# A change to a kernel

A Trainium2 kernel in raw Bass. Each change is traced through the code before it is run; then its result is given, and at the end why.

## The inputs

From the reference program:

~~~python
D_MODEL = 1024
BATCH = 1
SEQ = 256
DEPTH = 2
N_MIXERS = 2
N_EVEN = (DEPTH + 1) // 2
N_ODD = DEPTH // 2
NORM_EPS = 1e-6
RWKV_HEAD_DIM = 64
RWKV_HEADS = D_MODEL // RWKV_HEAD_DIM
LORA_DECAY = 64
LORA_AAA = 64
LORA_MV = 32
LORA_GATE = 160
LNX_EPS = 64e-5
N_SHIFT_MIX = 6
S5_GROUP = 16
S5_GROUPS = D_MODEL // S5_GROUP
S5_STATE = 64
S5_DT_MIN = 1e-3
S5_DT_MAX = 1e-1
S5_EIG_MAX = -1e-4
D_FF = 2816
N_EXPERTS = 8
TOP_K = 2
D_EXPERT = 3584
MOE_BLOCK = 256
kernel_name = 'rwkv7_s5_moe_hybrid'
~~~

The reference program's inputs, by name, type and shape:

~~~text
x: float32 [1, 256, 1024]
norm_mix: float32 [2, 1024]
norm_ffn: float32 [2, 1024]
final_norm: float32 [1024]
rwkv_mu: float32 [1, 6, 1024]
rwkv_w_rkv: float32 [1, 3, 1024, 1024]
rwkv_w0: float32 [1, 1024]
rwkv_w1: float32 [1, 1024, 64]
rwkv_w2: float32 [1, 64, 1024]
rwkv_a0: float32 [1, 1024]
rwkv_a1: float32 [1, 1024, 64]
rwkv_a2: float32 [1, 64, 1024]
rwkv_g1: float32 [1, 1024, 160]
rwkv_g2: float32 [1, 160, 1024]
rwkv_k_k: float32 [1, 1024]
rwkv_k_a: float32 [1, 1024]
rwkv_r_k: float32 [1, 16, 64]
rwkv_lnx_w: float32 [1, 1024]
rwkv_lnx_b: float32 [1, 1024]
rwkv_w_o: float32 [1, 1024, 1024]
rwkv_v0: float32 [0, 1024]
rwkv_v1: float32 [0, 1024, 32]
rwkv_v2: float32 [0, 32, 1024]
s5_lam_re: float32 [1, 64, 64]
s5_lam_im: float32 [1, 64, 64]
s5_log_step: float32 [1, 64]
s5_b_re: float32 [1, 64, 64, 16]
s5_b_im: float32 [1, 64, 64, 16]
s5_c_re: float32 [1, 64, 16, 64]
s5_c_im: float32 [1, 64, 16, 64]
s5_d: float32 [1, 1024]
s5_w_glu: float32 [1, 1024, 2048]
s5_b_glu: float32 [1, 2048]
ffn_gate: float32 [1, 1024, 2816]
ffn_up: float32 [1, 1024, 2816]
ffn_down: float32 [1, 2816, 1024]
moe_router: float32 [1, 1024, 8]
moe_gate: float32 [1, 8, 1024, 3584]
moe_up: float32 [1, 8, 1024, 3584]
moe_down: float32 [1, 8, 3584, 1024]
~~~

## The kernel

This version passes the check below. Parts that the changes do not touch are left out, as marked.

~~~python
from contextlib import ExitStack
import math
import numpy as np
import concourse.bass as bass
from concourse import mybir
F32 = mybir.dt.float32
I32 = mybir.dt.int32
U32 = mybir.dt.uint32
ALU = mybir.AluOpType
ACT = mybir.ActivationFunctionType
F32R = mybir.dt.float32r
AX_X = mybir.AxisListType.X
P = 128
D = 1024
T = 256
KC = D // P
HEADS, HD = 16, 64
FF, FE, NEXP = 2816, 3584, 8
STATES = 64
CH = 64
NORM_EPS, LNX_EPS = 1e-6, 64e-5
DECAY = math.exp(-0.5)
MAGIC = 1.5 * 2.0 ** 23
TWO_PI = 6.283185
NSQ = 16
NFFN = FF // P
NGLU = 8
# ... lines 28 to 35 stand in the diff
PARAMS = ["mix0", "mix1", "ffn0", "ffn1", "final", "mu0", "mu1", "mu2", "mu3", "mu4", "mu5", "w0", "a0",
          "k_k", "k_a", "r_k", "ln_w", "ln_b", "s5_d", "glu_a", "glu_b"]
C_ID, C_ONE, C_HEAD, C_M2, C_EYE, C_LVL = 0, 128, 256, 384, 512, 576
C_CUM = C_LVL + LEVELS * CH
C_IOTA = C_CUM + 128
C_TOK = C_IOTA + 128
C_E8 = C_TOK + 256
C_RST = C_E8 + 8
C_HSEL = C_RST + 512
C_END = C_HSEL + 128
SUM = slice(32, 32 + HEADS)
def shape_constants():
# ... lines 48 to 50 left out
    own, u = s % CH, np.arange(CH)[None, :]
# ... lines 52 to 68 left out
def build(nc, xT, prm_d, con_d, wsq, wffn, wglu, wmoe, lora1_d, lora2_d, s5p_d, s5b_d, s5c_d, rout_d, out_d):
    with ExitStack() as ctx:
        base = 16512
        usable = 229368
        def at(name, shape, dt, off_kb=None, off=None):
            o = base + (int(off_kb * 1024) if off is None else off)
            n = int(np.prod(shape[1:])) * 4
            assert o + n <= usable, (name, o, n)
            return nc.alloc_sbuf_tensor_at(name, shape, dt, offset=o)
        names = {}
        def S(name):
            if name not in names:
                names[name] = ctx.enter_context(nc.semaphore(name))
            return names[name]
        RING = at("RING", [P, NRING, NARROW], F32, 0)
        FRA = at("FRA", [P, 2, NARROW], F32, 0)
# ... lines 85 to 91 stand in the diff
        PRM = at("PRM", [P, len(PARAMS) * KC], F32, off=80 * 1024 + C_END * 4)
        NT_OFF = 80 * 1024 + C_END * 4 + len(PARAMS) * KC * 4
        NT = at("NT", [P, T], F32, off=NT_OFF)
        ROUT = at("ROUT", [P, KC, 8], F32, off=NT_OFF + T * 4)
# ... lines 96 to 121 left out
        AR = at("AR", [P, KC, 2, 2, 2, CH], F32, r(64))
# ... lines 123 to 133 left out
        LT = [at(f"LT{n}", [P, NG, 8, CH], F32, r(o)) for n, o in enumerate((56, 16))]
        GB = at("GB", [P, 2, KC, CH], F32, r(88))
        SS = at("SS", [P, 3, KC, CH], F32, r(56))
        RGS = at("RGS", [P, KC, 3, CH], F32, r(32))
        YY = at("YY", [P, KC, T], F32, r(16))
# ... lines 139 to 151 stand in the diff
        SQB = at("SQB", [P, KC, T], F32, r(88))
        FSG = at("FSG", [P, 2, T], F32, r(88))
        FHF = at("FHF", [P, 2, T], F32, r(90))
        FHH = at("FHH", [P, 2, T], F32R, r(92))
        FHL = at("FHL", [P, 2, T], F32R, r(94))
# ... lines 157 to 172 stand in the diff
        SELT = at("SELT", [P, T], F32R, r(61))
        MSG = at("MSG", [P, 2, P], F32, r(62))
        MHF = at("MHF", [P, 2, P], F32, r(63))
        XTOK = at("XTOK", [P, 2, D], F32, r(72))
# ... lines 177 to 191 left out
        PS = ctx.enter_context(nc.psum_tensor("PS", [P, 8, 512], F32))
        ident, ones = CON[:, C_ID:C_ID + P], CON[:, C_ONE:C_ONE + P]
        head_ones = CON[:, C_HEAD:C_HEAD + P]
        def prm(name, j=None):
            o = PARAMS.index(name) * KC
            if j is None:
                return PRM[:, o:o + KC].unsqueeze(2).to_broadcast([P, KC, T])
            return PRM[:, o + j:o + j + 1]
        def half(bank, h):
            return PS[:, bank, h * T:(h + 1) * T]
        def flat(ap):
            return ap.rearrange("p a b -> p (a b)")
        def item(n):
            return RING[:, n % NRING, :], S(f"f_in{n % NRING}"), 16 * (n // NRING + 1)
        def glu_in(t):
            if t < NRING:
                return S(f"f_in{t}"), 16 * (len(range(t, NSQ, NRING)) + 1)
            return S(f"fa_in{t - NRING}"), 16 * (NFFN // 2 + 1)
        def expert_in(part, b, n):
# ... lines 211 to 216 stand in the diff
        W_BANK = (6, 0, 1, 2)
        norm_sum = [half(7, 0)] * 3 + [half(7, 0), half(0, 0)]
        halves = (slice(0, KC // 2), slice(KC // 2, KC))
# ... lines 220 to 222 left out
            def link(ins):
                count[0] += 1
                ins.then_inc(S(name), 1)
                eng.wait_ge(S(name), count[0])
            return link
        @block.sync
        def _(sp):
            for n, h in enumerate(halves):
                sp.dma_start(HT[:, h, :], xT[:, h, :]).then_inc(S(f"x_in{n}"), 16)
            sp.dma_start(CON[:, 0:C_M2], con_d[:, 0:C_M2]).then_inc(S("const_in"), 16)
            sp.dma_start(PRM[:, :], prm_d).then_inc(S("const_in"), 16)
            def load(n, src):
                dest, landed, _ = item(n)
                sp.dma_start(dest[:, 0:src.shape[1]], src).then_inc(landed, 16)
            for n in range(NRING):
                load(n, wsq[ORDER[n]])
            sp.dma_start(LORA1[:, :, :], lora1_d).then_inc(S("lora_in"), 16)
            sp.dma_start(LORA2[:, :, :], lora2_d).then_inc(S("lora_in"), 16)
            sp.dma_start(CON[:, C_M2:], con_d[:, C_M2:]).then_inc(S("tables_in"), 16)
            sp.dma_start(ROUT[:, :, :], rout_d).then_inc(S("rout_in"), 16)
            for n in range(NRING, NSQ):
                sp.wait_ge(S("used"), n - NRING + 1)
                load(n, wsq[ORDER[n]])
            for t in range(NFFN):
                if t < 2:
                    sp.wait_ge(S("used"), 15)
                else:
                    sp.wait_ge(S("f_alo"), 2 * (t - 1))
                sp.dma_start(FRA[:, t % 2, :], wffn[t][:, 0:NARROW]).then_inc(S(f"fa_in{t % 2}"), 16)
                if t >= 2:
                    sp.wait_ge(S("f_blo"), t - 1)
                sp.dma_start(FRB[:, t % 2, :], wffn[t][:, NARROW:WIDE]).then_inc(S(f"fb_in{t % 2}"), 16)
            sp.wait_ge(S("used"), NSQ + NFFN)
            for t in range(NGLU):
                sp.dma_start(GLUW[:, t, :], wglu[t]).then_inc(glu_in(t)[0], 16)
            def load_a(b, n, ex):
# ... lines 259 to 266 stand in the diff
            load_a(0, 5, 0)
            sp.wait_ge(S("glu_used"), 2)
# ... lines 269 to 271 left out
            for n in range(NSLOT, FM):
                sp.wait_ge(S("m_alo"), 2 * (n - NSLOT + 1))
                load_a(0, n, 0)
                sp.wait_ge(S("m_blo"), n - NSLOT + 1)
                load_b(0, n, 0)
            def load_block(b, ex):
                for n in range(FM):
                    sp.wait_ge(S("m_alo"), b * (2 * FM) + 2 * (n - NSLOT + 1))
                    load_a(b, n, ex)
                    sp.wait_ge(S("m_blo"), b * FM + n - NSLOT + 1)
# ... lines 282 to 284 left out
            sp.wait_ge(S("meta"), 1)
# ... lines 286 to 293 left out
        def _(act):
# ... lines 295 to 378 left out
            def ffn_hi_a(t, h):
                if h == 0:
                    act.wait_ge(S(f"fa_in{t % 2}"), 16 * (t // 2 + 1))
                cols = slice(h * D, (h + 1) * D)
                act.activation(WHI[:, t % 2, cols], FRA[:, t % 2, cols], ACT.Copy).then_inc(S("f_ahi"), 1)
            def ffn_hi_b(t):
                act.wait_ge(S(f"fb_in{t % 2}"), 16 * (t // 2 + 1))
                act.activation(WHI[:, t % 2, NARROW:WIDE], FRB[:, t % 2, :], ACT.Copy).then_inc(S("f_bhi"), 1)
# ... lines 387 to 389 left out
            act.wait_ge(S("used"), 16)
# ... lines 391 to 394 left out
            for n, h in enumerate(halves):
                act.wait_ge(S("n_out"), 8 + 4 * (n + 1))
                act.activation(flat(FH[:, h, :]), flat(HNF[:, h, :]), ACT.Copy).then_inc(S("f_hi"), 1)
# ... lines 398 to 400 left out
            act.activation(S5T[:, 1, :], S5P[:, 2, :], ACT.Exp).then_inc(S("p_act"), 1)
            act.wait_ge(S("p_dve"), 1)
            act.activation(S5T[:, 4, :], S5T[:, 2, :], ACT.Tanh, scale=0.5).then_inc(S("p_act"), 1)
# ... lines 404 to 409 stand in the diff
                if t + 2 < NFFN:
                    ffn_hi_a(t + 2, 0)
                act.wait_ge(S("f_mul"), t + 1)
                act.activation(FHH[:, t % 2, :], FHF[:, t % 2, :], ACT.Copy).then_inc(S("f_hh"), 1)
                if t + 2 < NFFN:
                    ffn_hi_a(t + 2, 1)
                if t + 1 < NFFN:
# ... lines 417 to 447 stand in the diff
                act.wait_ge(S("h_out"), 6 + t + 1)
                square(3, SQG, slice(t, t + 1))
            def hi_a(b, n, h):
                if h == 0:
                    act.wait_ge(*expert_in("a", b, n))
                cols = slice(h * D, (h + 1) * D)
                act.activation(WHI[:, n % 2, cols], EXA[n % NSLOT][:, cols], ACT.Copy).then_inc(S("m_ahi"), 1)
            def hi_b(b, n, down_done=True):
# ... lines 456 to 458 left out
                act.activation(WHI[:, n % 2, NARROW:WIDE], EXB[n % NSLOT][:, :], ACT.Copy).then_inc(S("m_bhi"), 1)
# ... lines 460 to 464 left out
            for b in range(2):
                act.wait_ge(S("xt_ps"), b + 1)
                act.activation(XTOK[:, b, :], flat(PS[:, 2 * b:2 * b + 2, :]), ACT.Copy).then_inc(S("xt_sb"), 1)
# ... lines 468 to 521 left out
        def _(pe):
            def norm_part(n, sq, part, start, stop, per=1):
                pe.wait_ge(S("sq"), (0, 2, 6, 8, 16)[n] + part + 1)
                for k in range(part * per, part * per + per):
                    mm = pe.matmul(norm_sum[n], ones, sq[:, k, :], start=start and k == 0, stop=stop and k == KC - 1,
                                   skip_group_check=True)
# ... lines 528 to 535 left out
            def products(outs, w, x, ready=None, first=0):
                for h, out in enumerate(outs):
                    for k in range(KC):
                        if ready and h == 0:
                            pe.wait_ge(S(ready), first + k + 1)
                        mm = pe.matmul(out, w[:, h * D + k * P:h * D + (k + 1) * P], x[:, k, :], start=k == 0, stop=k == KC - 1)
                return mm
            def project(m, part, x):
# ... lines 544 to 548 left out
                first = {0: 0, 1: 32, 2: 40}[m]
# ... lines 550 to 744 left out
            def own_outputs(g, odd):
# ... lines 746 to 756 left out
                for jj in range(2):
                    for c2 in range(2):
                        for hh in range(2):
# ... lines 760 to 764 left out
                            mm = pe.matmul(out, PA[g // 2][tok, g % 2, n, 0, :], MB[tok, 1, g, n, :], start=False, stop=c == 0,
                                           skip_group_check=True)
                mm.then_inc(S("own_odd" if odd else "own"), 1)
            def gates(g):
                bank = G_BANK[g]
# ... lines 770 to 775 left out
            def outputs_of_state(c):
# ... lines 777 to 779 left out
                for g in range(NG):
                    for jj in range(2):
                        for hh in range(2):
                            j = 2 * g + jj
                            out = PS[rows[hh], Y_BANK[g], jj * T + c * CH:jj * T + (c + 1) * CH]
                            mm = pe.matmul(out, SS[rows[hh], c - 1, j, :], RGS[rows[hh], j, RG_AT[c], :], start=False, stop=True,
                                           skip_group_check=True)
# ... lines 787 to 868 left out
            def three(out, w, first, xh, xl, k_count, start, stop):
                mm = None
                for k in range(k_count):
                    cols = slice(first + k * P, first + (k + 1) * P)
# ... lines 873 to 886 left out
            def ffn_down(t):
                pe.wait_ge(S("f_blo"), t + 1)
                pe.wait_ge(S("f_hl"), t + 1)
                for n in range(KC):
# ... lines 891 to 954 stand in the diff
            pe.wait_ge(S("n_out"), 32)
            pe.wait_ge(S("rout_in"), 16)
            for b in range(2):
                for k in range(KC):
                    mm = pe.matmul(PS[:, 4, 8 * b:8 * b + 8], HN[:, k, b * P:(b + 1) * P], ROUT[:, k, :],
                                   start=k == 0, stop=k == KC - 1)
                mm.then_inc(S("logits"), 1)
            for b in range(2):
                for k in range(KC):
                    tr = pe.transpose(PS[:, 2 * b + k // 4, k % 4 * P:(k % 4 + 1) * P], HN[:, k, b * P:(b + 1) * P], ident)
                tr.then_inc(S("xt_ps"), 1)
# ... lines 966 to 973 left out
            def gate_up(b, n):
                pe.wait_ge(S("m_alo"), b * (2 * FM) + 2 * n + 2)
                for k in range(KC):
                    cols = slice(k * T, (k + 1) * T)
# ... lines 978 to 986 left out
            def down(b, n):
                pe.wait_ge(S("m_blo"), b * FM + n + 1)
                pe.wait_ge(S("m_hl"), b * FM + n + 1)
                for c in range(2):
                    cols = slice(NARROW + c * 512, NARROW + (c + 1) * 512)
# ... lines 992 to 1002 left out
            def slots_back(b):
                for n in range(2):
                    pe.transpose(PS[:, 7, n * P:(n + 1) * P], SEL[:, n, :], ident)
                for n in range(2):
                    mm = pe.matmul(PS[:, 7, T:T + 1], SEL[:, n, :], GCOL[:, n, :], start=n == 0, stop=n == 1,
                                   skip_group_check=True)
# ... lines 1009 to 1065 left out
        def _(dve):
            link = chain(dve, "dve_chain")
            tt, ts, stt = dve.tensor_tensor, dve.tensor_scalar, dve.scalar_tensor_tensor
# ... lines 1069 to 1140 left out
            for g in range(NG):
                pair = slice(2 * g, 2 * g + 2)
                tokens = lambda x: x[:, pair, :].rearrange(by_chunk, t=CH)
                own = lambda x, odd: x[:, pair, :].rearrange("p u (c e t) -> p u c e t", e=2, t=CH)[:, :, :, odd, :]
# ... lines 1145 to 1171 left out
            for n0 in range(4 * LEVELS):
                l, g = n0 // 4, n0 % 4
                bank = 2 + 2 * (n0 % 3)
# ... lines 1175 to 1227 left out
            def ffn_lo_a(t, h):
                dve.wait_ge(S("f_ahi"), 2 * t + h + 1)
                cols = slice(h * D, (h + 1) * D)
# ... lines 1231 to 1250 left out
            tt(q(8), q(3), q(9), ALU.subtract).then_inc(S("p_dve"), 1)
            def parameters():
                dve.wait_ge(S("p_act"), 2)
                link(ts(q(5), q(4), -1.0, 1.0, ALU.mult, ALU.add))
                link(dve.reciprocal(q(5), q(5)))
                link(stt(q(6), q(4), 2.0, q(5), ALU.mult, ALU.mult))
                link(ts(q(7), q(6), 1.0, None, ALU.add))
                dve.wait_ge(S("p_act"), 4)
                link(stt(q(11), q(10), 2.0, q(10), ALU.mult, ALU.mult))
                link(ts(q(12), q(11), -1.0, 1.0, ALU.mult, ALU.add))
# ... lines 1261 to 1266 stand in the diff
                link(dve.reciprocal(q(16), q(16)))
                link(tt(q(9), q(14), q(0), ALU.mult))
                link(tt(q(17), q(15), lam_im, ALU.mult))
                link(tt(q(9), q(9), q(17), ALU.add))
                link(tt(q(9), q(9), q(16), ALU.mult))
                link(tt(q(15), q(15), q(0), ALU.mult))
# ... lines 1273 to 1295 stand in the diff
                dve.wait_ge(S("f_silu"), t + 1)
                tt(FHF[:, t % 2, :], FSG[:, t % 2, :], half(t % 3, 1), ALU.mult).then_inc(S("f_mul"), 1)
                if t + 2 < NFFN:
                    ffn_lo_a(t + 2, 0)
                dve.wait_ge(S("f_hh"), t + 1)
                tt(FHL[:, t % 2, :], FHF[:, t % 2, :], FHH[:, t % 2, :].bitcast(F32), ALU.subtract).then_inc(S("f_hl"), 1)
                if t + 2 < NFFN:
# ... lines 1303 to 1321 stand in the diff
            dve.wait_ge(S("h_out"), 6)
            norm(2, "mix1", HN[:, :, :])
            def turn_by(n):
                v = n % 2
# ... lines 1326 to 1332 stand in the diff
                v = n % 2
                dve.wait_ge(S("s_lin"), n + 1)
                dve.wait_ge(S("s_ab"), n + 1)
                tt(SA[:, v, 0, :], SA[:, v, 0, :], SB_[:, v, 1, :], ALU.add).then_inc(S("s_rot"), 1)
                tt(SA[:, v, 1, :], SA[:, v, 1, :], SB_[:, v, 0, :], ALU.subtract).then_inc(S("s_rot"), 1)
            def scan(n):
# ... lines 1339 to 1357 stand in the diff
                stt(GHF[:, t % 4, :], half(t % 4, 0), prm("glu_a", t), GSG[:, t % 4, :], ALU.add, ALU.mult).then_inc(S("g_mul"), 1)
                dve.wait_ge(S("g_mul"), t + 1)
                tt(HT[:, t, :], HT[:, t, :], GHF[:, t % 4, :], ALU.add).then_inc(S("h_out"), 1)
            dve.wait_ge(S("h_out"), 6 + NGLU)
            def lo_a(b, n, h):
                dve.wait_ge(S("m_ahi"), b * (2 * FM) + 2 * n + h + 1)
                cols = slice(h * D, (h + 1) * D)
# ... lines 1365 to 1496 left out
        def _(pool):
# ... lines 1498 to 1501 left out
            pool.wait_ge(S("used"), 12)
            for c in range(2):
                tt(DW[:, c], eye, WC[:, :, c + 1].unsqueeze(2).to_broadcast([P, KC, CH]), ALU.mult).then_inc(S("dw"), 1)
            for l in range(LEVELS):
                mask = CON[:, C_LVL + l * CH:C_LVL + (l + 1) * CH].unsqueeze(1).to_broadcast([P, 8, CH])
                for g in range(NG):
# ... lines 1508 to 1510 left out
                    elif l == 2:
                        pool.wait_ge(S("z_ps"), g + 1)
                    elif l > 2:
                        pool.wait_ge(S("y_ps"), 4 * (l - 3) + g + 1)
# ... lines 1515 to 1533 stand in the diff
    g = {k: np.asarray(v) for k, v in inputs.items()}
    col = lambda v: v.reshape(KC, P).T
    vectors = [g["norm_mix"][0], g["norm_mix"][1], g["norm_ffn"][0], g["norm_ffn"][1], g["final_norm"],
               *g["rwkv_mu"][0], g["rwkv_w0"][0], g["rwkv_a0"][0], g["rwkv_k_k"][0], g["rwkv_k_a"][0],
               g["rwkv_r_k"][0].reshape(D), g["rwkv_lnx_w"][0], g["rwkv_lnx_b"][0], g["s5_d"][0],
# ... lines 1539 to 1548 left out
    lora1 = np.concatenate([g["rwkv_w1"][0], g["rwkv_a1"][0], g["rwkv_g1"][0]], axis=1)
    lora2 = np.zeros((P, 3, D), np.float32)
    lora2[0:64, 0], lora2[64:128, 0] = g["rwkv_w2"][0], g["rwkv_a2"][0]
    lora2[:, 1], lora2[0:32, 2] = g["rwkv_g2"][0][0:P], g["rwkv_g2"][0][P:]
# ... lines 1553 to 1564 stand in the diff
        "con": shape_constants(),
        "wsq": rkvo.reshape(NSQ, 2, P, D).transpose(0, 2, 1, 3).reshape(NSQ, P, 2 * D),
        "wffn": ffn_items(g["ffn_gate"][0], g["ffn_up"][0], g["ffn_down"][0]),
        "wglu": np.concatenate([glu[:KC], glu[KC:]], axis=2),
        "wmoe": np.concatenate([expert_items(g["moe_gate"][0, e], g["moe_up"][0, e], g["moe_down"][0, e])
                                for e in range(NEXP)]),
# ... lines 1571 to 1578 stand in the diff
    nc = bacc.Bacc("TRN2", target_bir_lowering=False, num_devices=1)
# ... lines 1580 to 1585 left out
~~~

## The check

Each version is built for the chip and then run in the instruction-level simulator with its race detector on. The run must end, and the outputs must be finite and agree with the reference within bounds. A version can fail by a data race, a semaphore race, a deadlock, NaN or inf, wrong values, a read of memory that it has not written, or a refusal by the build. The simulator fills memory that was never written with NaN and refuses most reads of bytes that still belong to an earlier tile. The race detector takes semaphore waits and drains, with what follows from them, as order. Queue order serves between TensorE's matmuls and transposes, except in the row-tile case below; on another engine it does not order a compute instruction's write after an earlier compute instruction's read, whatever the distance. It also counts as data races, when nothing orders them, two engines on one PSUM bank and 32-partition quadrant, reads included; two matmuls from different row tiles of one tiling mode into one bank and quadrant; and two Pool instructions in which different Q7 cores both read or both write the same 16 partitions, the cores being counted from each operand's start partition. A wait on an engine's compute instruction covers its earlier compute instructions. Most reads of SBUF or PSUM bytes last written under another tensor's name are refused, padding included.

## Change 1, to the kernel above

~~~diff
--- before.py
+++ after.py
@@ -28,8 +28,9 @@
 NRING, NSLOT = 6, 7
 ORDER = (4, 5, 6, 7, 0, 1, 2, 3, *range(8, 16))
 NG = 4
-TURN_AT = (8, 9, 10, 11)
-SINES_AT = (7, 11, 15, 19)
+STEP = 4
+NQ = 4
+CHUNKS = T // STEP
 FM = FE // P
 WIDE, NARROW = 3 * D, 2 * D
 LEVELS = 6
@@ -85,7 +86,6 @@
         FRB = at("FRB", [P, 2, D], F32, 16)
         WHI = at("WHI", [P, 2, WIDE], F32R, 24)
         WLO = at("WLO", [P, 2, WIDE], F32R, 48)
-        DIAG = at("DIAG", [P, KC, P], F32, 0)
         GLUW = at("GLUW", [P, NGLU, NARROW], F32, 8)
         HT = at("HT", [P, KC, T], F32, 72)
         CON = at("CON", [P, C_END], F32, 80)
@@ -139,13 +139,21 @@
         GG = at("GG", [P, KC, T], F32, r(24))
         T1 = at("T1", [P, KC, T], F32, r(40))
         T2 = at("T2", [P, KC, T], F32, r(0))
-        COS = at("COS", [P, 32, T], F32, r(0))
-        SIN = at("SIN", [P, 32, T], F32, r(32))
-        PT = [at(f"PT{n}", [P, D], F32, r(o)) for n, o in enumerate((24, 28, 56, 60))]
+        COS = at("COS", [P, 2 * NQ, T], F32, r(0))
+        SIN = at("SIN", [P, 2 * NQ, T], F32, r(8))
+        BD = [at(f"BD{n}", [P, 2, 32, 16], F32, o) for n, o in enumerate((r(0), r(4), r(8)))]
+        CD = [at(f"CD{n}", [P, 2, 32, 16], F32, r(o)) for n, o in enumerate((96, 100, 104, 108))]
+        BCT = [at(f"BCT{n}", [P, 32, 16], F32, r(o)) for n, o in enumerate((12, 14))]
+        CW = at("CW", [P, STEP + 1, 2, 32, 32], F32, r(16))
+        BK2 = at("BK2", [P, 2, 32, 32], F32, r(56))
+        BK = [CW[:, STEP], CW[:, 0], BK2[:, :, :, :]]
+        MAG = at("MAG", [P, 2 * NQ, T], F32, r(16))
+        BBT = [at(f"BBT{n}", [P, 2, KC, P], F32, r(o)) for n, o in enumerate((80, 104, 96, 56))]
+        TAP = [at(f"TAP{n}", [P, 4, STEP, 32], F32, off=80 * 1024 + o * 4) for n, o in enumerate((C_RST, C_M2))]
+        PQ = at("PQ", [P, NQ, 2, T], F32, 0)
         FH = at("FH", [P, KC, T], F32R, r(64))
         FL = at("FL", [P, KC, T], F32R, r(72))
         HNF = at("HNF", [P, KC, T], F32, r(80))
-        BBT = at("BBT", [P, 2, KC, P], F32, r(80))
         SA = at("SA", [P, 2, 2, T], F32, r(72))
         SB_ = at("SB", [P, 2, 2, T], F32, r(76))
         HN = at("HN", [P, KC, T], F32, r(64))
@@ -157,16 +165,13 @@
         GSG = at("GSG", [P, 4, T], F32, r(88))
         GHF = at("GHF", [P, 4, T], F32, r(92))
         SGS = at("SGS", [P, 2, 2, T], F32, r(88))
-        SPC = at("SPC", [P, 2, 2, T], F32, r(92))
-        SPS = at("SPS", [P, 2, 2, T], F32, r(96))
+        SPC = at("SPC", [P, 2, T], F32, r(92))
+        SPS = at("SPS", [P, 2, T], F32, r(94))
         SQG = at("SQG", [P, KC, T], F32, r(96))
-        BRE = at("BRE", [P, D], F32, r(96))
-        BIM = at("BIM", [P, D], F32, r(100))
-        NCRE = at("NCRE", [P, D], F32, r(100))
-        CRE = at("CRE", [P, D], F32, r(104))
-        CIM = at("CIM", [P, D], F32, r(108))
         S5P = at("S5P", [P, 3, 32], F32, r(112))
-        S5T = at("S5T", [P, 18, 32], F32, off=r(112) * 1024 + 384)
+        S5T = at("S5T", [P, 21, 32], F32, off=r(112) * 1024 + 384)
+        DD = at("DD", [P, KC, 32], F32, off=r(115) * 1024 + 512)
+        E32 = at("E32", [P, 32], F32, off=r(115) * 1024 + 384)
         EXA = [at(f"EXA{n}", [P, NARROW], F32, o) for n, o in enumerate((r(0), r(8), r(16), r(24), r(32), 0, 8))]
         EXB = [at(f"EXB{n}", [P, D], F32, o) for n, o in enumerate((r(40), r(44), r(48), r(52), r(56), 16, 20))]
         SEL = at("SEL", [P, 2, P], F32, r(60))
@@ -211,6 +216,8 @@
             return S(f"m{part}_in{n % NSLOT}"), (b * (FM // NSLOT) + n // NSLOT + 1) * 16
         def after(b, n):
             return (b, n) if n < FM else (b + 1, n - FM)
+        ROUNDS = {4: (0, 0), 5: (0, 2), 6: (None, 0), 8: (1, 0), 9: (1, 2), 10: (2, 0), 11: (2, 2), 12: (3, 0), 13: (3, 2)}
+        TURNED = (0, 6, 10, 14)
         Y_BANK = (4, 0, 1, 2)
         RG_AT = (None, 0, 2, 1)
         G_BANK = (5, 6, 7, 3)
@@ -259,8 +266,7 @@
                 sp.dma_start(EXA[n % NSLOT][:, :], wmoe[ex * FM + n][:, 0:NARROW]).then_inc(expert_in("a", b, n)[0], 16)
             def load_b(b, n, ex):
                 sp.dma_start(EXB[n % NSLOT][:, :], wmoe[ex * FM + n][:, NARROW:WIDE]).then_inc(expert_in("b", b, n)[0], 16)
-            sp.wait_ge(S("s_prod"), 64)
-            sp.wait_ge(S("s_lin"), 32)
+            sp.wait_ge(S("yq_ps"), KC)
             for n in range(5):
                 load_a(0, n, 0)
                 load_b(0, n, 0)
@@ -404,6 +410,55 @@
             act.wait_ge(S("p_dve"), 2)
             act.activation(S5T[:, 10, :], S5T[:, 8, :], ACT.Sin, scale=TWO_PI / 2).then_inc(S("p_act"), 1)
             act.activation(S5T[:, 13, :], S5T[:, 8, :], ACT.Sin, scale=TWO_PI).then_inc(S("p_act"), 1)
+            def expand(dest, src, m, scale=1.0):
+                for h in range(2):
+                    own = slice(h * STATES, (h + 1) * STATES)
+                    act.activation(dest[own, m, :, 16 * h:16 * h + 16], src[own, m, :, :], ACT.Copy, scale=scale)\
+                       .then_inc(S("blk"), 1)
+            def turned_back(k, n):
+                act.wait_ge(S("bt_ps"), TURNED[k] + n + 1)
+                act.activation(flat(BBT[k][:, n // 2, n % 2 * 4:n % 2 * 4 + 4, :]), PS[:, 3, :], ACT.Copy).then_inc(S("bt_sb"), 1)
+            def tap_back(n):
+                act.wait_ge(S("bb"), 10)
+                act.wait_ge(S("bt_ps"), 4 + n + 1)
+                act.activation(TAP[n][:, :, :, :].rearrange("p a b c -> p (a b c)"), PS[:, 3, :], ACT.Copy).then_inc(S("bt_sb"), 1)
+            def between(t):
+                if t in (1, 3, 4, 5):
+                    n = (1, 3, 4, 5).index(t)
+                    if n == 0:
+                        act.wait_ge(S("zero"), 2)
+                        act.wait_ge(S("c_in"), 32)
+                    else:
+                        act.wait_ge(S("bb"), 2 + 2 * n)
+                    expand(CW[:, n], CD[n], 0)
+                    expand(CW[:, n], CD[n], 1, -1.0)
+                if t in (2, 7, 8, 10):
+                    dest, src, ready = {2: (0, 1, 2), 7: (1, 2, 12), 8: (2, 1, 14), 10: (1, 2, 16)}[t]
+                    act.wait_ge(S("bb"), ready)
+                    if t in (7, 8):
+                        act.wait_ge(S("bt_ps"), 6)
+                    elif t == 10:
+                        act.wait_ge(S("bt_ps"), TURNED[1] + 4)
+                    for m in range(2):
+                        expand(BK[dest], BD[src], m)
+                if t == 9:
+                    act.wait_ge(S("bb"), 10)
+                    act.wait_ge(S("bt_ps"), 6)
+                    expand(CW[:, STEP], CD[0], 0)
+                    expand(CW[:, STEP], CD[0], 1, -1.0)
+                if t in ROUNDS:
+                    k, n = ROUNDS[t]
+                    for x in (n, n + 1):
+                        if k is None:
+                            tap_back(x)
+                        else:
+                            turned_back(k, x)
+                if t in (16, 20):
+                    n = (16, 20).index(t)
+                    part = slice(NQ * n, NQ * n + NQ)
+                    act.wait_ge(S("table"), NQ * (n + 1))
+                    for x in (SIN, COS):
+                        act.activation(flat(x[:, part, :]), flat(x[:, part, :]), ACT.Sin, scale=TWO_PI).then_inc(S("trig"), 1)
             for t in range(NFFN):
                 act.wait_ge(S("f_ps"), t + 1)
                 act.activation(FSG[:, t % 2, :], half(t % 3, 0), ACT.Silu).then_inc(S("f_silu"), 1)
@@ -417,31 +472,14 @@
                     if t >= 1:
                         act.wait_ge(S("used"), NSQ + t)
                     ffn_hi_b(t + 1)
-                if t in TURN_AT:
-                    n = TURN_AT.index(t)
-                    act.wait_ge(S("bt_ps"), n + 1)
-                    act.activation(flat(BBT[:, n // 2, n % 2 * 4:n % 2 * 4 + 4, :]), PS[:, 3, :], ACT.Copy).then_inc(S("bt_sb"), 1)
-                if t == TURN_AT[3]:
-                    act.wait_ge(S("c_in"), 32)
-                    act.wait_ge(S("bt_ps"), 4)
-                    act.activation(NCRE[:, :], CRE[:, :], ACT.Copy, scale=-1.0).then_inc(S("c_neg"), 1)
-                    act.activation(CIM[:, :], CIM[:, :], ACT.Copy, scale=-1.0).then_inc(S("c_neg"), 1)
-                if t in SINES_AT:
-                    n = SINES_AT.index(t)
-                    part = slice(8 * n, 8 * n + 8)
-                    act.wait_ge(S("table"), 4 * n + 4)
-                    for x in (SIN, COS):
-                        act.activation(flat(x[:, part, :]), flat(x[:, part, :]), ACT.Sin, scale=TWO_PI).then_inc(S("trig"), 1)
+                between(t)
             for n, h in enumerate(halves):
                 act.wait_ge(S("h_out"), 5 + n)
                 square(2, SQB, h)
             root(2)
-            act.wait_ge(S("used"), NSQ + NFFN)
             for c in range(KC):
-                act.activation(DIAG[:, c, :], ident, ACT.Copy, scale=prm("s5_d", c)).then_inc(S("diag"), 1)
-            for c in range(KC):
-                act.wait_ge(S("yq_ps"), 4 * c + 4)
-                act.activation(HN[:, c, :], PS[:, 4 + c % 2, 0:T], ACT.Gelu_apprx_tanh).then_inc(S("s_y"), 1)
+                act.wait_ge(S("yq_ps"), c + 1)
+                act.activation(HN[:, c, :], half(4 + c // 2, c % 2), ACT.Gelu_apprx_tanh).then_inc(S("s_y"), 1)
             for t in range(NGLU):
                 act.wait_ge(S("glu_used"), t + 1)
                 act.activation(GSG[:, t % 4, :], half(t % 4, 1), ACT.Sigmoid, bias=prm("glu_b", t)).then_inc(S("g_sig"), 1)
@@ -891,64 +929,108 @@
                     mm = three(half(4 + n // 2, n % 2), t % 2, NARROW + n * P, lambda k: FHH[:, t % 2, :],
                                lambda k: FHL[:, t % 2, :], 1, t == 0 and n % 2 == 0, True)
                 mm.then_inc(S("used"), 1)
+            def turn_round(k, n):
+                done = TURNED[k] + n
+                pe.wait_ge(S("blk"), (8, 24, 28, 36)[k])
+                if done > 0:
+                    pe.wait_ge(S("bt_sb"), done)
+                for c in range(4):
+                    first = 4 * (n % 2 * 4 + c)
+                    tr = pe.transpose(PS[:, 3, c * P:(c + 1) * P], flat(BK[(0, 1, 2, 1)[k]][:, n // 2, first:first + 4, :]), ident)
+                tr.then_inc(S("bt_ps"), 1)
+            def tap_round(n):
+                pe.wait_ge(S("blk"), 20)
+                pe.wait_ge(S("bt_sb"), 4 + n)
+                for c in range(4):
+                    for m in range(2):
+                        for q in range(NQ):
+                            j = 4 * (4 * n + c) + q
+                            mm = pe.matmul(PS[32 * q:32 * q + 32, 3, c * P:(c + 1) * P], BK[0][:, m, j, :], CW[:, 0:STEP, m, j, :],
+                                           start=m == 0, stop=m == 1, skip_group_check=True)
+                mm.then_inc(S("bt_ps"), 1)
+            def prepare(t, x):
+                if t in ROUNDS:
+                    k, n = ROUNDS[t]
+                    if k is None:
+                        tap_round(n + x)
+                    else:
+                        turn_round(k, n + x)
             for t in range(NFFN):
                 ffn_gate_up(t)
-                if t in TURN_AT:
-                    n = TURN_AT.index(t)
-                    pe.wait_ge(S("bb"), n // 2 + 1)
-                    if n > 0:
-                        pe.wait_ge(S("bt_sb"), n)
-                    for c in range(4):
-                        cc = n % 2 * 4 + c
-                        tr = pe.transpose(PS[:, 3, c * P:(c + 1) * P], (BRE, BIM)[n // 2][:, cc * P:(cc + 1) * P], ident)
-                    tr.then_inc(S("bt_ps"), 1)
+                prepare(t, 0)
                 if t >= 1:
                     ffn_down(t - 1)
+                prepare(t, 1)
             ffn_down(NFFN - 1)
             pe.wait_ge(S("h_out"), 6)
             norm(2, SQB)
-            def drive(n):
-                c, q = n // 4, n % 4
-                rows = slice(32 * q, 32 * q + 32)
-                if q == 0:
-                    pe.wait_ge(S("n_out"), 16 + c + 1)
-                if n >= 4:
-                    pe.wait_ge(S("s_lin"), n - 3)
-                for m in range(2):
-                    mm = pe.matmul(half(q, m), BBT[rows, m, c, :], HN[rows, c, :], start=True, stop=True,
-                                   tile_position=(32 * q, 0))
-                mm.then_inc(S("bu_ps"), 1)
-            def read_out(n):
-                c, q, v = n // 4, n % 4, n % 2
-                bank = 4 + c % 2
-                rows = slice(32 * q, 32 * q + 32)
-                cols = slice(c * P + 32 * q, c * P + 32 * q + 32)
-                if q == 0:
-                    if c >= 2:
-                        pe.wait_ge(S("s_y"), c - 1)
-                    pe.matmul(PS[:, bank, 0:T], DIAG[:, c, :], HN[:, c, :], start=True, stop=False, skip_group_check=True)
-                pe.wait_ge(S("s_prod"), 2 * n + 2)
-                for m, (w, x) in enumerate(((CRE, SPC[:, v, 0, :]), (NCRE, SPS[:, v, 1, :]),
-                                            (CIM, SPS[:, v, 0, :]), (CIM, SPC[:, v, 1, :]))):
-                    mm = pe.matmul(PS[rows, bank, 0:T], w[:, cols], x, start=False, stop=m == 3, skip_group_check=True)
-                mm.then_inc(S("yq_ps"), 1)
-            pe.wait_ge(S("bt_sb"), 4)
+            by_step = lambda x: x.rearrange("p (n i) -> p n i", i=STEP)
+            strip = lambda q: slice(32 * q, 32 * q + 32)
+            def drive(part):
+                for cc in range(4):
+                    c = 4 * part + cc
+                    if part == 0 or cc == 0:
+                        pe.wait_ge(S("n_out"), 16 + (c + 1 if part == 0 else KC))
+                    for m in range(2):
+                        for i in range(STEP):
+                            for q in range(NQ):
+                                if part == 1 and cc == 0 and m == 0 and i == 0:
+                                    pe.wait_ge(S("s_lin"), q + 1)
+                                first = m * T + cc * CHUNKS
+                                mm = pe.matmul(PS[:, q, first:first + CHUNKS], BBT[STEP - 1 - i][strip(q), m, c, :],
+                                               by_step(HN[strip(q), c, :])[:, :, i], start=i == 0, stop=i == STEP - 1,
+                                               tile_position=(32 * q, 0), skip_group_check=True)
+                                if cc == 3 and m == 1 and i == STEP - 1:
+                                    mm.then_inc(S("bu_ps"), 1)
+            def taps(part):
+                for c in range(4 * part, 4 * part + 4):
+                    for d in range(STEP):
+                        for q in range(NQ):
+                            out = by_step(PS[strip(q), 4 + c // 2, c % 2 * T:(c % 2 + 1) * T])
+                            pe.matmul(out[:, :, d:STEP], TAP[c // 4][strip(q), c % 4, d, :],
+                                      by_step(HN[strip(q), c, :])[:, :, 0:STEP - d], start=c % 2 == 0 and d == 0, stop=False,
+                                      tile_position=(32 * q, 32 * q), skip_group_check=True)
+            def read_out(part):
+                pe.wait_ge(S("s_prod"), 16 * (part + 1))
+                for cc in range(4):
+                    c = 4 * part + cc
+                    for i in range(STEP):
+                        for m in range(2):
+                            for q in range(NQ):
+                                out = by_step(PS[strip(q), 4 + c // 2, c % 2 * T:(c % 2 + 1) * T])
+                                mm = pe.matmul(out[:, 1:CHUNKS, i], CW[:, i + 1, m, 4 * c + q, :],
+                                               PQ[:, q, m, cc * CHUNKS:(cc + 1) * CHUNKS - 1], start=False,
+                                               stop=i == STEP - 1 and m == 1, skip_group_check=True)
+                    mm.then_inc(S("yq_ps"), 1)
+            def glu_part(t, chunks, first):
+                for h in range(2):
+                    for k in chunks:
+                        if t == 0 and h == 0:
+                            pe.wait_ge(S("s_y"), k + 1)
+                        mm = pe.matmul(half(t % 4, h), GLUW[:, t, h * D + k * P:h * D + (k + 1) * P], HN[:, k, :],
+                                       start=first and h == 0 and k == chunks[0], stop=k == KC - 1, skip_group_check=True)
+                return mm
+            pe.wait_ge(S("bt_sb"), 18)
             pe.wait_ge(S("n_var"), 3)
-            for n in range(3):
-                drive(n)
-            pe.wait_ge(S("diag"), KC)
-            pe.wait_ge(S("c_neg"), 2)
-            for n in range(32):
-                if n + 3 < 32:
-                    drive(n + 3)
-                read_out(n)
-            pe.wait_ge(S("s_lin"), 32)
+            drive(0)
+            pe.wait_ge(S("taps"), 2)
+            taps(0)
+            drive(1)
+            taps(1)
+            read_out(0)
+            for t in range(4):
+                pe.wait_ge(*glu_in(t))
+                pe.wait_ge(S("s_lin"), NQ + t + 1)
+                glu_part(t, range(0, 4), True)
+            read_out(1)
             for t in range(NGLU):
-                pe.wait_ge(*glu_in(t))
-                if t >= 4:
+                if t < 4:
+                    mm = glu_part(t, range(4, 8), False)
+                else:
+                    pe.wait_ge(*glu_in(t))
                     pe.wait_ge(S("g_mul"), t - 3)
-                products((half(t % 4, 0), half(t % 4, 1)), GLUW[:, t, :], HN, "s_y" if t == 0 else None)\
-                    .then_inc(S("glu_used"), 1)
+                    mm = glu_part(t, range(8), True)
+                mm.then_inc(S("glu_used"), 1)
                 if t > 0:
                     norm_part(3, SQG, t - 1, t == 1, False)
             norm_part(3, SQG, NGLU - 1, False, True)
@@ -1261,6 +1343,10 @@
                 link(tt(q(14), q(6), q(12), ALU.mult))
                 link(tt(q(14), q(14), q(11), ALU.subtract))
                 link(tt(q(15), q(7), q(13), ALU.mult))
+                link(tt(q(18), q(7), q(12), ALU.mult))
+                link(dve.tensor_copy(q(19), q(15)))
+                link(tt(q(20), q(7), q(7), ALU.mult))
+                link(tt(q(20), q(20), q(20), ALU.mult))
                 link(tt(q(16), q(0), q(0), ALU.mult))
                 link(tt(q(17), lam_im, lam_im, ALU.mult))
                 link(tt(q(16), q(16), q(17), ALU.add))
@@ -1273,23 +1359,68 @@
                 link(tt(q(14), q(14), lam_im, ALU.mult))
                 link(tt(q(15), q(15), q(14), ALU.subtract))
                 link(tt(q(15), q(15), q(16), ALU.mult))
-            tiles = lambda x: x[:, :].rearrange("p (j c) -> p j c", c=32)
-            coef = lambda n: S5T[:, n, :].unsqueeze(2).to_broadcast([P, 32, 32])
+            coef = lambda n: S5T[:, n, :].unsqueeze(2).to_broadcast([P, 32, 16])
+            tok = CON[:, C_TOK + STEP - 1:C_TOK + T:STEP]
+            made = [0]
+            def complex_by(dest, src, c_re, c_im):
+                u, w = BCT
+                for m, op in ((0, ALU.subtract), (1, ALU.add)):
+                    if made[0] > 0:
+                        dve.wait_ge(S("bb"), made[0])
+                    made[0] += 1
+                    tt(u[:, :, :], src[:, m], coef(c_re), ALU.mult)
+                    link(tt(w[:, :, :], src[:, 1 - m], coef(c_im), ALU.mult))
+                    tt(dest[:, m], u[:, :, :], w[:, :, :], op).then_inc(S("bb"), 1)
             def table(n):
-                two = slice(2 * n, 2 * n + 2)
-                tok = CON[:, C_TOK:C_TOK + T]
-                sin, cos = flat(SIN[:, two, :]), flat(COS[:, two, :])
-                for j in range(2 * n, 2 * n + 2):
-                    ts(COS[:, j, :], tok, S5T[:, 8, j:j + 1], MAGIC, ALU.mult, ALU.add).then_inc(S("t_round"), 1)
-                dve.wait_ge(S("t_round"), 2 * n + 2)
+                sin, cos = SIN[:, n, :], COS[:, n, :]
+                tiles = [(slice(cc * CHUNKS, (cc + 1) * CHUNKS), 16 * (n // NQ) + 4 * cc + n % NQ) for cc in range(4)]
+                for own, j in tiles:
+                    ts(COS[:, n, own], tok, S5T[:, 8, j:j + 1], MAGIC, ALU.mult, ALU.add).then_inc(S("t_round"), 1)
+                dve.wait_ge(S("t_round"), 4 * n + 4)
                 link(ts(cos, cos, MAGIC, None, ALU.subtract))
-                for j in range(2 * n, 2 * n + 2):
-                    stt(SIN[:, j, :], tok, S5T[:, 8, j:j + 1], COS[:, j, :], ALU.mult, ALU.subtract).then_inc(S("t_sin"), 1)
-                dve.wait_ge(S("t_sin"), 2 * n + 2)
+                for own, j in tiles:
+                    stt(SIN[:, n, own], tok, S5T[:, 8, j:j + 1], COS[:, n, own], ALU.mult, ALU.subtract).then_inc(S("t_sin"), 1)
+                dve.wait_ge(S("t_sin"), 4 * n + 4)
                 link(ts(cos, sin, 0.25, MAGIC, ALU.add, ALU.add))
                 link(ts(cos, cos, MAGIC, 0.25, ALU.subtract, ALU.subtract))
                 tt(cos, sin, cos, ALU.subtract).then_inc(S("table"), 1)
                 dve.wait_ge(S("table"), n + 1)
+            def prepare(t):
+                if t == 0:
+                    parameters()
+                elif t == 1:
+                    dve.wait_ge(S("b_in"), 32)
+                    complex_by(BD[1], BD[0], 9, 15)
+                elif t < 6:
+                    if t == 2:
+                        dve.wait_ge(S("c_in"), 32)
+                    elif t == 5:
+                        dve.wait_ge(S("blk"), 4)
+                        link(tt(E32[:, :], CON[:, C_EYE:C_EYE + 32], CON[:, C_EYE + 32:C_EYE + 64], ALU.add))
+                        o = PARAMS.index("s5_d") * KC
+                        link(tt(DD[:, :, :], E32[:, :].unsqueeze(1).to_broadcast([P, KC, 32]),
+                                PRM[:, o:o + KC].unsqueeze(2).to_broadcast([P, KC, 32]), ALU.mult))
+                    dve.wait_ge(S("bb"), 2 * t - 2)
+                    complex_by(CD[(t - 1) % 4], CD[t - 2], 18, 19)
+                elif t < 9:
+                    if t > 6:
+                        dve.wait_ge(S("blk"), (8, 24)[t - 7])
+                    dve.wait_ge(S("bb"), 2 * t - 2)
+                    complex_by(BD[1 + (t - 5) % 2], BD[1 + t % 2], 18, 19)
+                elif t == 9:
+                    dve.wait_ge(S("bt_sb"), 6)
+                    for n in range(2):
+                        tt(TAP[n][:, :, 0, :], TAP[n][:, :, 0, :], DD[:, 4 * n:4 * n + 4, :], ALU.add).then_inc(S("taps"), 1)
+                elif 11 <= t < 19:
+                    dve.wait_ge(S("blk"), 36)
+                    table(t - 11)
+                elif t == 19:
+                    dve.wait_ge(S("bt_ps"), 18)
+                    for part in range(2):
+                        own = MAG[:, NQ * part:NQ * part + NQ, :].rearrange("p q (c n) -> p q c n", c=4)
+                        mag = S5T[:, 20, 16 * part:16 * part + 16].rearrange("p (c q) -> p q c", q=NQ)
+                        link(dve.tensor_copy(own, mag.unsqueeze(3).to_broadcast([P, NQ, 4, CHUNKS])))
+                        dve.memset(own[:, :, :, 0], 0.0).then_inc(S("mag"), 1)
             ffn_lo_a(1, 1)
             ffn_lo_b(0)
             for t in range(NFFN):
@@ -1303,19 +1434,7 @@
                     ffn_lo_a(t + 2, 1)
                 if t + 1 < NFFN:
                     ffn_lo_b(t + 1)
-                if t == 0:
-                    parameters()
-                elif t == 1:
-                    dve.wait_ge(S("b_in"), 32)
-                    for x, src, c in ((0, BRE, 9), (1, BIM, 15), (2, BIM, 9), (3, BRE, 15)):
-                        tt(tiles(PT[x]), tiles(src), coef(c), ALU.mult).then_inc(S("bb_part"), 1)
-                elif t == 2:
-                    dve.wait_ge(S("bb_part"), 4)
-                    tt(BRE[:, :], PT[0][:, :], PT[1][:, :], ALU.subtract).then_inc(S("bb"), 1)
-                    tt(BIM[:, :], PT[2][:, :], PT[3][:, :], ALU.add).then_inc(S("bb"), 1)
-                    dve.wait_ge(S("bb"), 2)
-                elif t < 19:
-                    table(t - 3)
+                prepare(t)
             dve.wait_ge(S("used"), NSQ + NFFN)
             for n, h in enumerate(halves):
                 tt(flat(HT[:, h, :]), flat(HT[:, h, :]), flat(PS[:, 4 + 2 * n:6 + 2 * n, :]), ALU.add).then_inc(S("h_out"), 1)
@@ -1326,7 +1445,7 @@
                 dve.wait_ge(S("bu_ps"), n + 1)
                 if n >= 2:
                     dve.wait_ge(S("s_g"), 2 * n - 2)
-                bu = PS[:, n % 4, :].rearrange("p (a t) -> p a t", a=2)
+                bu = PS[:, n % NQ, :].rearrange("p (a t) -> p a t", a=2)
                 for x, trig, done in ((SA, COS, "s_ab"), (SB_, SIN, "s_lin")):
                     tt(x[:, v, :, :], bu, trig[:, n:n + 1, :].to_broadcast([P, 2, T]), ALU.mult).then_inc(S(done), 1)
             def rotate(n):
@@ -1339,19 +1458,18 @@
                 v = n % 2
                 dve.wait_ge(S("s_rot"), 2 * n + 2)
                 if n >= 2:
-                    dve.wait_ge(S("s_prod"), 2 * n - 2)
+                    dve.wait_ge(S("s_prod"), 4 * n - 6)
                 for m in range(2):
-                    dve.tensor_tensor_scan(SGS[:, v, m, :], S5T[:, 7, n:n + 1].to_broadcast([P, T]), SA[:, v, m, :],
-                                           0.0, ALU.mult, ALU.add).then_inc(S("s_g"), 1)
-            dve.wait_ge(S("bt_sb"), 4)
-            dve.wait_ge(S("trig"), 8)
+                    dve.tensor_tensor_scan(SGS[:, v, m, :], MAG[:, n, :], SA[:, v, m, :], 0.0, ALU.mult, ALU.add).then_inc(S("s_g"), 1)
+            dve.wait_ge(S("mag"), 2)
+            dve.wait_ge(S("trig"), 4)
             turn_by(0)
             rotate(0)
-            for n in range(32):
-                if n < 31:
+            for n in range(2 * NQ):
+                if n < 2 * NQ - 1:
                     turn_by(n + 1)
                 scan(n)
-                if n < 31:
+                if n < 2 * NQ - 1:
                     rotate(n + 1)
             for t in range(NGLU):
                 dve.wait_ge(S("g_sig"), t + 1)
@@ -1515,19 +1633,27 @@
                     tt(LT[l % 2][:, g], MB[:, 0, g], mask, ALU.mult).then_inc(S("lt"), 1)
             pool.wait_ge(S("yg"), 4)
             pool.dma_start(S5P[:, :, :], s5p_d).then_inc(S("s5_in"), 16)
-            pool.dma_start(BRE[:, :], s5b_d[0]).then_inc(S("b_in"), 16)
-            pool.dma_start(BIM[:, :], s5b_d[1]).then_inc(S("b_in"), 16)
-            pool.dma_start(CRE[:, :], s5c_d[0]).then_inc(S("c_in"), 16)
-            pool.dma_start(CIM[:, :], s5c_d[1]).then_inc(S("c_in"), 16)
-            pool.wait_ge(S("trig"), 8)
-            for n in range(32):
-                v = n % 2
+            for m in range(2):
+                pool.dma_start(BD[0][:, m].rearrange("p a b -> p (a b)"), s5b_d[m]).then_inc(S("b_in"), 16)
+            for m in range(2):
+                pool.dma_start(CD[0][:, m].rearrange("p a b -> p (a b)"), s5c_d[m]).then_inc(S("c_in"), 16)
+            pool.wait_ge(S("used"), NSQ)
+            pool.memset(CW[:, :, :, :, :].rearrange("p a b c d -> p (a b c d)"), 0.0).then_inc(S("zero"), 1)
+            pool.memset(BK2[:, :, :, :].rearrange("p a b c -> p (a b c)"), 0.0).then_inc(S("zero"), 1)
+            pool.wait_ge(S("trig"), 4)
+            pool.wait_ge(S("used"), NSQ + NFFN)
+            for n in range(2 * NQ):
+                v, q = n % 2, n % NQ
                 pool.wait_ge(S("s_g"), 2 * n + 2)
-                if n >= 2:
-                    pool.wait_ge(S("yq_ps"), n - 1)
+                if n > 0:
+                    pool.wait_ge(S("s_prod"), 4 * n)
                 for x, trig in ((SPC, COS), (SPS, SIN)):
-                    tt(x[:, v, :, :], SGS[:, v, :, :], trig[:, n:n + 1, :].to_broadcast([P, 2, T]),
-                       ALU.mult).then_inc(S("s_prod"), 1)
+                    tt(x[:, :, :], SGS[:, v, :, :], trig[:, n:n + 1, :].to_broadcast([P, 2, T]), ALU.mult).then_inc(S("s_prod"), 1)
+                if n >= NQ:
+                    pool.wait_ge(S("yq_ps"), 4)
+                pool.wait_ge(S("s_prod"), 4 * n + 2)
+                tt(PQ[:, q, 0, :], SPC[:, 0, :], SPS[:, 1, :], ALU.subtract).then_inc(S("s_prod"), 1)
+                tt(PQ[:, q, 1, :], SPS[:, 0, :], SPC[:, 1, :], ALU.add).then_inc(S("s_prod"), 1)
 def kernel(**inputs):
     import concourse.bacc as bacc
     from concourse.bass_utils import run_bass_kernel_spmd
@@ -1553,12 +1679,8 @@
     lora2[SUM, 2] = np.arange(HEADS)[:, None] == np.arange(D)[None, :] // HD
     by_state = lambda v: v.reshape(32, P).T
     steps = np.repeat(g["s5_log_step"][0], STATES)
-    def blocks(v):
-        out = np.zeros((2, STATES, 32, 2, 16), np.float32)
-        v = v.reshape(32, 2, STATES, 16)
-        for n in range(2):
-            out[n, :, :, n] = v[:, n].transpose(1, 0, 2)
-        return out.reshape(P, D)
+    def by_group(v):
+        return v.reshape(32, 2, STATES, 16).transpose(1, 2, 0, 3).reshape(P, 512)
     arrays = {
         "xT": g["x"][0].T.reshape(KC, P, T).transpose(1, 0, 2),
         "prm": np.stack([col(v) for v in vectors], axis=1).reshape(P, -1),
@@ -1571,8 +1693,8 @@
         "lora1": lora1.reshape(KC, P, 288).transpose(1, 0, 2),
         "lora2": lora2,
         "s5p": np.stack([by_state(g["s5_lam_re"][0]), by_state(g["s5_lam_im"][0]), by_state(steps)], axis=1),
-        "s5b": np.stack([blocks(g["s5_b_re"][0]), blocks(g["s5_b_im"][0])]),
-        "s5c": np.stack([blocks(g["s5_c_re"][0].transpose(0, 2, 1)), blocks(g["s5_c_im"][0].transpose(0, 2, 1))]),
+        "s5b": np.stack([by_group(g["s5_b_re"][0]), by_group(g["s5_b_im"][0])]),
+        "s5c": np.stack([by_group(g["s5_c_re"][0].transpose(0, 2, 1)), by_group(g["s5_c_im"][0].transpose(0, 2, 1))]),
         "rout": g["moe_router"][0].reshape(KC, P, NEXP).transpose(1, 0, 2),
     }
     arrays = {f"in_{k}": np.ascontiguousarray(v) for k, v in arrays.items()}
~~~

### Trace

1. The hunks, in order.
   - Constants: STEP=4, NQ=4, CHUNKS=64. DIAG goes.
   - Buffers: COS/SIN shrink to 8 rows. New are BD, CD, BCT, CW (40 KiB at r(16)), BK2, MAG (over CW[:,0]), four BBT, TAP over CON's RST and M2..LVL columns, PQ at 0, DD and E32. SPC/SPS shrink, S5T grows to 21 rows.
   - ROUNDS and TURNED are added. The SP expert load waits on `yq_ps` 8.
   - Act: `expand` (`blk`), `turned_back`/`tap_back` (`bt_sb`), two sine parts, and a gelu that reads banks 4..7 by halves.
   - PE: turn and tap rounds in bank 3, then `drive`, `taps`, `read_out`, `glu_part`.
   - DVE: `complex_by` (`bb`), tables, MAG, eight turns.
   - Pool: new DMAs, `zero` memsets, PQ products.
   - Host: `by_group`.

2. Do the `blk` thresholds (8, 24, 28, 36) and 20 match? `expand` gives two per call. Act t=1 gives 4, t=2 gives 8, t=3, 4, 5 give 12, 16, 20, t=7 gives 24, t=8 gives 28, t=9 gives 32, t=10 gives 36. Turn 0 needs BK[0] at 8, the taps need CW[:,0..3] at 20, turn 1 needs 24, turn 2 needs 28, turn 3 needs 36. All agree.

3. `bb` rises by 2 per `complex_by`: t=1 gives 2, up to 16 at t=8. Act t=3 waits 4 and reads CD[1], made at t=2; t=5 waits 8 for CD[3]. DVE t=5 overwrites CD[0] after `blk` 4. Act t=7 reads BD[2] at 12, t=8 reads BD[1] at 14, t=10 reads BD[2] at 16. DVE overwrites BD[1] after `blk` 8 and BD[2] after `blk` 24. No count is off.

4. Is CD[0], read by Act at t=9, safe under BBT[2], which Act writes at t=10? Queue order does not serve there. `turn_round(2,0)` waits `bt_sb` 10, whose tenth increment follows the t=9 expand in Act's stream, and `turned_back` then waits `bt_ps` 11. That chain orders it. BBT[3] over BK2 waits `bt_ps` 15, after turn 2. CW[:,0] refilled at t=7 waits `bt_ps` 6, and CW[:,4] refilled at t=9 waits the same 6, after the taps.

5. Bank 3 has 18 rounds: turns 0..3 give 4 each and the taps 2. TURNED (0, 6, 10, 14) fits. Each PE round waits for the previous `bt_sb`, so PE and Act alternate on the bank. MAG is written after `bt_ps` 18, when CW[:,0] has no reader left; `read_out` uses only CW[:, i+1].

6. TAP[1] covers floats 384..896 of CON, including C_EYE. DVE reads C_EYE at t=5 for E32 before `bb` 10, and `tap_back` waits `bb` 10. TAP[0] covers 1480..1992, so C_TOK (1216..1472) and C_HSEL survive. Any later readers of M2 or LVL would be in lines left out, and the last use of T2 under BD[0] at r(0) is in them; no finding rests on them. The function `r` is also left out, so the space total cannot be formed.

7. The tables run for n=0..7 at t=11..18, with four tiles each and `t_round` reaching 4n+4. They start after `blk` 36, which implies `bb` 16, so BD and BCT are free. Sine parts at t=16 and 20 wait for `table` 4 and 8; `trig` ends at 4. MAG zeroes the first column of each 64-column segment, which resets the scan between tiles.

8. In `drive`, row tile q writes only bank q, so different row tiles do not share a bank. `start=i == 0` clears bits only when no other group is open there. `drive(1)` waits `s_lin` q+1 before bank q; DVE reads again after `bu_ps` 5..8. `taps` put row tile q into quadrant q alone. The odd c of each pair starts with bits cleared by the even c's start, hence overwrites.

9. Can the scan stages lock? Pool gives four `s_prod` per n. `scan(n)` waits 4n-6, the SPS product of n-2. `read_out(0)` waits 16, which needs scan 3, after `turn_by(4)`, which needs `drive(1)`, which of the scan stages needs only `s_lin` 1..4. Pool n=4 waits `yq_ps` 4 before reusing PQ. The GLU's `s_lin` waits of 5..8 need Pool up to n=5 (s_prod 22 at most), which `read_out(0)` releases. No cycle appears.

10. The gelu: `act.wait_ge(S("yq_ps"), c + 1)`, then a read of `half(4 + c // 2, c % 2)`. PE's `read_out(0)` waits once, `pe.wait_ge(S("s_prod"), 16 * (part + 1))`, then runs cc=0..3 and increments `yq_ps` after each. For c=0 the output is bank 4, columns 0..255; for c=1 it is bank 4, columns 256..511. Both cover all four quadrants through `strip(q)`.
    After the first increment Act may read bank 4 on partitions 0..127. PE goes straight on to the 32 matmuls of c=1 into the same bank and quadrants. Is anything between them? `read_out` has no wait on `s_y`; the first such wait is in `glu_part(0, ...)`, after all of part 0. The old code alternated `4 + c % 2` and waited `s_y` c-1 before reuse; those waits went with it.
    The PSUM page of the Trainium skill says that a TensorE write with a ScalarE read on one bank and quadrant collides even at disjoint columns. The pairs c=2/3 (bank 5), 4/5 and 6/7 repeat it.

11. Remaining places: HN chunks 0..3 are overwritten by the gelu after both drives and both taps, which precede `yq_ps` 1 on PE. The expert DMAs start at `yq_ps` 8, after the last PQ, CW and COS reads. GSG and GHF over SGS and SPC follow `glu_used`, hence `s_prod` 32.

12. The printed counts agree and no cycle was found. The one fault is the unordered pair in bank 4: Act's gelu of chunk 0 against PE's matmuls of chunk 1. It needs no special schedule to be unordered, so the race detector should report it at the first read-out. The forecast is a data race on a PSUM bank.

Verdict before the run: it fails with a data race (chance of passing: 5 in 100).

### Result

The version failed with a data race.

~~~text
PsumBankConflict: PSUM bank conflict (core 0): Activation READ(PS) and the earlier PE WRITE(PS) both use PSUM bank 4, partitions 0-31, and nothing orders them: the earlier instruction is PE instruction #4261 and engine Activation is only synchronized with PE instructions through #4248.
Prior Instruction I-9375 :  PE Matmult out=[dt.float32@PS_set+2309:[[4096, 32], [4, 63]]] in=[dt.float32@PQ_126_set+320:[[2048, 128], [1, 63]], dt.float32@CW_117_set+5248:[[10240, 128], [1, 32]]] start_tensor_calc=False stop_tensor_calc=False tile_size=(128, 32) tile_position=(0, 0) 
Current Instruction I-2160 : ACT Activation wait:S[yq_ps]>=1 out=[dt.float32@HN_132_set:[[2048, 128], [1, 256]]] in=[dt.float32@PS_set+2048:[[4096, 128], [1, 256]], 0, 1, 0] func=ActivationFunctionType.Gelu_apprx_tanh  update:S[s_y]++1
~~~

## Trying a fix

Step 10 found this. The message's Activation READ is chunk 0's gelu after `yq_ps` 1; through #4248 it knows only chunk 0's matmuls. PE #4261 writes chunk 1 (offset 2309, bank 4, partitions 0-31). Each read must wait for its bank pair's second increment.

~~~diff
--- before.py
+++ after.py
@@ -479,5 +479,5 @@
             root(2)
             for c in range(KC):
-                act.wait_ge(S("yq_ps"), c + 1)
+                act.wait_ge(S("yq_ps"), 2 * (c // 2) + 2)
                 act.activation(HN[:, c, :], half(4 + c // 2, c % 2), ACT.Gelu_apprx_tanh).then_inc(S("s_y"), 1)
             for t in range(NGLU):
~~~

The waits become 2, 2, 4, 4, 6, 6, 8, 8, so both chunks of a bank are finished before Act reads it. PE's next output goes to another bank. No new cycle appears: `read_out(0)` reaches 4 without needing `s_y`, and `read_out(1)` reaches 8 after only `s_y` 4. Later writes to bank 7 follow `sq`. The remaining risk is a fault that the race hid, such as wrong values in the new block form or an overlap in lines left out. Chance of passing: 80 in 100.

The patched version passed the check.

The run confirms that pairing the waits orders every gelu after both chunks of its bank; the patched version was not run on a chip. The patch cures the fault and gives up only the overlap of an even chunk's gelu with its bank partner's read-out. "Each read must wait" is too strong: a PE wait on `s_y` before the partner would also order them. "After only `s_y` 4" leaves out the `glu_in` and `s_lin` 5..8 waits ahead of `read_out(1)` and its own wait for `s_prod` 32; none of these needs a later gelu, so the finding of no cycle stands.

## Why change 1 failed

The PSUM page of the Trainium skill decides it: two engines on one bank and 32-partition quadrant need ordering, even at disjoint columns. The old kernel alternated `4 + c % 2` and waited `s_y` c-1 before reusing a bank. By that page, accesses that overlap in time on a chip raise `PSUM_COLLISION`, and the reader mostly gets wrong data. Not run on a chip.

The trace in hindsight. Step 10 decided it, with the right banks, wait and matmul count. Its column ranges are the whole halves; the read-out's matmuls write only columns 4..255 and 260..511 of them, which changes nothing in the finding. Step 9 is wrong in "need Pool up to n=5 (s_prod 22 at most)". `s_lin` 8 comes from `turn_by(7)`, which runs after `scan(5)`; that scan waits `s_prod` 4·5-6 = 14, reached at Pool n=3. So the GLU waits need only n=3, and the finding of no cycle stands more easily. Step 6 left any later M2 and LVL uses, the last T2 use and the function `r` to unprinted lines; the patched version, which changes only the gelu's wait, settles these uses in the simulator, along with step 9's lock question, while the space total is checked by the assert in `at` during the build, which change 1 had already passed.

To carry over. When a change packs two output chunks into one PSUM bank and drops the wait before reuse, check whether the reader of the first chunk can start while TensorE still writes the second in the same 32-partition quadrants, since disjoint columns do not separate them.
